# A change to a kernel

A Trainium2 kernel in raw Bass. Each change is traced through the code before it is run; then its result is given, and at the end why.

## The inputs

From the reference program:

~~~python
D_MODEL = 1024
BATCH = 1
SEQ = 256
DEPTH = 2
CHUNK = 64
PLE_DIM = 256
N_A_LAYERS = DEPTH // 2
N_B_LAYERS = DEPTH - N_A_LAYERS
N_DENSE = (DEPTH + 1) // 2
N_MOE = DEPTH // 2
RET_HEADS = 4
RET_QK_DIM = D_MODEL // RET_HEADS
RET_V_DIM = 2 * RET_QK_DIM
RET_QK_WIDTH = RET_HEADS * RET_QK_DIM
RET_V_WIDTH = RET_HEADS * RET_V_DIM
ROPE_BASE = 10000.0
ATT_HEADS = 16
ATT_HEAD_DIM = D_MODEL // ATT_HEADS
ATT_WIDTH = ATT_HEADS * ATT_HEAD_DIM
LEFT_CHUNKS = 8
BAND = (LEFT_CHUNKS + 1) * CHUNK
REL_CLIP = 256
N_REL = REL_CLIP + CHUNK
D_FF_DENSE = 2816
N_EXPERTS = 8
TOP_K = 2
D_FF_EXPERT = 3584
EPS = 1e-6
HEAD_DIM = 64
N_SB = 6
N_DSA = 6
N_IDX = 8
IDX_DIM = 64
TOPK_MAX = 256
N_HG = 4
HG_DK = 128
HG_DV = 64
D_FF = 4 * D_MODEL
ROPE_THETA = 500000.0
ROT_DIM = HEAD_DIM // 4
Q_BLOCK = 128
HG_CHUNK = 64
F_MIN = 1e-12
NEG = -1e30
W_SB = N_SB * HEAD_DIM
W_DSA = N_DSA * HEAD_DIM
W_HF = N_HG * HG_DK
W_HV = N_HG * HG_DV
IDX_SCALE = (IDX_DIM * N_IDX) ** -0.5
def setup_inputs(seed=0):
    out = dict(first_inputs(seed))
    for name, value in second_inputs(seed + 1).items():
        if name != "x":
            out[name + "_2"] = value
    return out
def setup_inputs(seed=0):
    import zlib
    import numpy as np
    out = dict(_drawn_inputs(seed))
    spreads = {}
    factors = {'norm_mix_2': 4.253,
     'qn_dsa_2': 8.0,
     'kn_dsa_2': 8.0,
     'hgrn_lb_2': 8.0,
     'hgrn_onorm_2': 8.0,
     'norm_mlp_2': 3.416}
    for name, (base, spread) in spreads.items():
        noise = np.random.default_rng([zlib.crc32(name.encode()), seed]).standard_normal(out[name].shape)
        drawn = base * np.exp(spread * noise) if base else spread * noise
        out[name] = __import__('jax').numpy.asarray(drawn.astype(out[name].dtype))
    for name, factor in factors.items():
        out[name] = (out[name] * factor).astype(out[name].dtype)
    return out
~~~

## The kernel

This version passes the check below. Parts that the changes do not touch are left out, as marked.

~~~python
from contextlib import ExitStack
import numpy as np
import concourse.bass as bass
from concourse import mybir
F32 = mybir.dt.float32
F32R = mybir.dt.float32r
I32 = mybir.dt.int32
U8 = mybir.dt.uint8
U32 = mybir.dt.uint32
ALU = mybir.AluOpType
ACT = mybir.ActivationFunctionType
AX = mybir.AxisListType
P = 128
S, D = 256, 1024
TT, KD = S // P, D // P
# ... lines 16 to 19 left out
HEADS_A, DH = 16, 64
# ... lines 21 to 24 left out
HEADS_S, HEADS_D, HEADS_I, HEADS_H = 6, 6, 8, 4
# ... lines 26 to 79 left out
    full = np.where(d >= 0, np.exp(np.maximum(d, 0)[None] * lg[:, None, None]), 0.0) * DK_R ** -0.5
# ... lines 81 to 89 left out
        self.m, self.count, self.turn, self.per = m, {}, None, {}
        self.used, self.rounded, self.limit = 0, 0, m.before_experts
    def up(self, sem, n=1):
        self.count[sem] = self.count.get(sem, 0) + n
        return n
    def at(self, sem, less=0):
        value = self.count.get(sem, 0) - less + (CREDIT if sem in self.m.credited else 0)
        if self.turn is not None and sem in self.per:
            return self.turn * self.per[sem] + value
        assert value > 0, sem
        return value
# ... lines 101 to 106 left out
        self.turn, self.per = turn, per
# ... lines 108 to 114 left out
        self.turn, self.per = None, {}
class TensorSide(Ledger):
# ... lines 117 to 122 left out
    def room(self, ring, after=0):
        return self.given(ring.full, self.count.get(ring.full, 0) + after - 1)
    def bank(self, ring, after=0):
        return self.m.ps[:, ring.banks[(self.count.get(ring.full, 0) + after) % 2], :]
# ... lines 127 to 140 left out
    def mm(self, out, lhsT, rhs, start=True, stop=True):
        return self.pe.matmul(out, lhsT, rhs, start=start, stop=stop, skip_group_check=True)
    def done_with(self, n=1):
        self.unreturned += n
    def give_back(self, ins):
        if self.unreturned:
            ins.then_inc(self.returned, self.up(self.returned, self.unreturned))
            self.unreturned = 0
# ... lines 149 to 156 left out
        self.full, self.drained, self.banks = full, drained, banks
# ... lines 158 to 161 left out
def rows(name, w, first, n):
    return [Slab(name, w, (first + c) * P, min(2, n - c), 0, D) for c in range(0, n, 2)]
# ... lines 164 to 220 left out
class Arena:
    def __init__(self, region, start=0):
        self.region, self.at = region, start
    def take(self, *dims, rows=P):
        n = int(np.prod(dims))
        view = self.region[0:rows, self.at:self.at + n]
        self.at += n
        assert self.at <= self.region.shape[1], self.at
        if len(dims) == 1:
            return view
        names = "abcd"[:len(dims)]
        return view.rearrange(f"p ({' '.join(names)}) -> p {' '.join(names)}",
                              **{k: d for k, d in zip(names, dims)})
ARENA = 25424
def place(nc, ctx):
# ... lines 236 to 245 left out
    m.xn = sb("xn", [P, TT, D])
# ... lines 247 to 259 left out
    m.arena = split_sb("arena", [P, ARENA])
# ... lines 261 to 271 left out
    m.vector_step = sem("vector_step")
# ... lines 273 to 279 left out
    m.a_drained = sem("a_drained")
    m.v_full = sem("v_full")
    m.v_drained = sem("v_drained")
    m.acc_full = sem("acc_full")
    m.acc_drained = sem("acc_drained")
# ... lines 285 to 299 left out
    m.logits = sem("logits")
# ... lines 301 to 313 left out
    m.gates_ready = sem("gates_ready")
# ... lines 315 to 348 left out
    m.ident = c("ident")
# ... lines 350 to 386 left out
    m.y = a.take(D)
# ... lines 388 to 403 left out
    a = Arena(m.arena)
    m.b_gate = a.take(TT, 3 * D)
    m.b_sqk = a.take(6, S)
# ... lines 407 to 412 left out
    m.turned = Arena(m.arena, a.at - 9 * S).take(9 * S)
    m.blocked = a.take(384)
    m.top8 = a.take(8)
    m.b_o = a.take(8, S)
# ... lines 417 to 419 left out
    m.mixed = Arena(m.arena, a.at).take(TT, D)
    m.b_q, m.b_f = a.take(HEADS_H, S), a.take(HEADS_H, S)
    start = a.at
    m.b_b, m.b_e = a.take(HEADS_H, S), a.take(HEADS_H, S)
    m.b_t = Arena(m.arena, a.at).take(TT, 584)
    m.b_w = [a.take(HEADS_H, S) for _ in range(2)] + [m.xn[:, 1, :].rearrange("p (h n) -> p h n", h=HEADS_H)]
    m.pairs2 = a.take(3, 512)
    a = Arena(m.arena, start)
    m.sp = [a.take(384) for _ in range(3)]
    m.score = a.take(384)
    m.left = [a.take(384) for _ in range(2)]
    a = Arena(m.arena, start)
    m.zs = [a.take(384) for _ in range(HEADS_S)]
    m.ss = [a.take(384) for _ in range(HEADS_S)]
    m.cum = a.take(384)
    a = Arena(m.arena, start - 2 * HEADS_H * S)
    m.pp = [a.take(384) for _ in range(3)]
    m.ppT = [a.take(384) for _ in range(2)]
    a = Arena(m.arena, start)
    m.d_s = [a.take(384) for _ in range(3)]
    m.d_p = [a.take(384) for _ in range(3)]
    m.d_pT = [a.take(384) for _ in range(2)]
    m.o_high_hg = m.b_on.rearrange("p t n -> p (t n)").rearrange("p (c n) -> p c n", c=2)
    m.o_high_sb = m.i_qT[:, 0:3, :]
    m.o_high_dsa = m.b_sqk[:, 0:3, :]
    m.level_words = sb("levels", [P, DEPTHS * P // 4], I32)
    m.levels = m.level_words.bitcast(U8).rearrange("p (m n) -> p m n", m=DEPTHS)
    m.reset = m.xn[:, 0, :]
# ... lines 448 to 451 left out
def vector_root(dve, L, m, n, width):
    dve.tensor_scalar(m.small[:, 16:16 + n], m.small[:, 0:n], 1.0 / width, EPS, ALU.mult, ALU.add).then_inc(
# ... lines 454 to 458 left out
def scalar_norm(act, L, m, casts=1, turned=True):
    act.activation(m.small[:, 185:186], m.eps, ACT.Sqrt)
    for t in range(TT):
# ... lines 462 to 465 left out
        act.activation(m.small[:, 32 + t:33 + t], m.small[:, t:t + 1], ACT.Sqrt, bias=m.eps, scale=1.0 / D).then_inc(
# ... lines 467 to 470 left out
    for t in range(TT if casts else 0):
        for half in range(2):
            act.wait_ge(m.n.drained, L.next(m.n.drained))
            for x, high in outs:
                at = (slice(None), slice(4 * half, 4 * half + 4), slice(t * P, (t + 1) * P))
# ... lines 476 to 481 left out
def vector_norm(dve, L, m, outs, keep=False):
    for t in range(TT):
        rstd = vector_rstd(dve, L, m, t)
        out, x = (m.xn[:, t, :], m.h[:, t, :]) if keep else (m.diag[:, t, :], m.ident)
        dve.tensor_scalar(out, x, rstd, None, ALU.mult).then_inc(m.xn_ready, L.up(m.xn_ready))
    at = lambda t, half: (slice(None), slice(4 * half, 4 * half + 4), slice(t * P, (t + 1) * P))
    for t in range(TT):
# ... lines 489 to 495 left out
        if not keep:
            for half in range(2):
                dve.wait_ge(m.cast, L.count.get(m.cast, 0) + (2 * t + half) * len(outs) + 1)
                _, x, high = outs[0]
                dve.tensor_tensor(as_rounded(m, x[at(t, half)]), x[at(t, half)], as_rounded(m, high[at(t, half)]),
                                  ALU.subtract).then_inc(m.parted, L.up(m.parted))
    if not keep:
        L.up(m.cast, 4 * len(outs))
    for _, x, high in outs[1:]:
        dve.wait_ge(m.cast, L.at(m.cast))
        for t in range(TT):
            for half in range(2):
                dve.tensor_tensor(as_rounded(m, x[at(t, half)]), x[at(t, half)], as_rounded(m, high[at(t, half)]),
                                  ALU.subtract).then_inc(m.parted, L.up(m.parted))
def tensor_norm(pe, L, m, keep=False):
    pe.wait_ge(m.acc_drained, L.sums_taken())
    for t in range(TT):
        pe.wait_ge(m.xn_ready, L.next(m.xn_ready))
        for half in range(2):
            pe.wait_ge(m.n.drained, L.room(m.n))
# ... lines 516 to 527 left out
def scalar_split(act, L, m, used=1):
    L.used += used
    while L.rounded < min(L.used + AHEAD, L.limit):
        n, slab = L.rounded, m.stream[L.rounded]
        act.wait_ge(m.landed[n % RING], 16 * (n // RING + 1))
        if n >= HIGHS:
            act.wait_ge(m.slabs_read, n - HIGHS + 1)
        size = slab.chunks * slab.width
        act.activation(as_rounded(m, m.highs[n % HIGHS][:, 0:size]), m.slots[n % RING][:, 0:size],
                       ACT.Copy).then_inc(m.rounded, 1)
        L.rounded += 1
def vector_lows(dve, L, m, used=1):
    L.used += used
    while L.rounded < min(L.used + AHEAD, L.limit):
        n, slab = L.rounded, m.stream[L.rounded]
        size = slab.chunks * slab.width
        slot = m.slots[n % RING][:, 0:size]
        dve.wait_ge(m.rounded, n + 1)
        dve.tensor_tensor(as_rounded(m, slot), slot,
                          as_rounded(m, m.highs[n % HIGHS][:, 0:size]), ALU.subtract).then_inc(
            m.slabs_split, 1)
        L.rounded += 1
def vector_split(dve, L, m, x, high):
    dve.tensor_copy(as_rounded(m, high), x).then_inc(m.vector_step, L.up(m.vector_step))
    dve.wait_ge(m.vector_step, L.at(m.vector_step))
    dve.tensor_tensor(as_rounded(m, x), x, as_rounded(m, high), ALU.subtract).then_inc(m.parted, L.up(m.parted))
# ... lines 554 to 557 left out
def tensor_tall(pe, L, m, name, x, ring):
    w = L.slab(name)
    pe.wait_ge(m.slabs_split, L.read)
    pe.wait_ge(ring.drained, L.room(ring))
    bank = L.bank(ring)
# ... lines 563 to 569 left out
def tensor_wide_first(pe, L, m, name, x, ring):
    w = [L.slab(name), L.slab(name)]
    n = w[0][0].shape[2]
    for t in range(TT):
        pe.wait_ge(m.parted, L.next(m.parted, 2))
        pe.wait_ge(ring.drained, L.room(ring))
        bank = L.bank(ring)
# ... lines 577 to 586 left out
def tensor_wide_tile(pe, L, m, w, t, x, ring):
    pe.wait_ge(ring.drained, L.room(ring))
    bank = L.bank(ring)
# ... lines 590 to 601 left out
def tensor_wide_quarter(pe, L, m, w, banks, half, t, x, ring):
    if t == 0:
        pe.wait_ge(m.slabs_split, L.read - 1 + half)
    if half == 0:
        pe.wait_ge(ring.drained, L.room(ring, t))
# ... lines 607 to 615 left out
def tensor_wide(pe, L, m, name, x, ring):
# ... lines 617 to 619 left out
    for half in range(2):
        pe.wait_ge(m.slabs_split, L.read - 1 + half)
        for t in range(TT):
            if half == 0:
                pe.wait_ge(ring.drained, L.room(ring, t))
# ... lines 625 to 631 left out
def tensor_rows(pe, L, m, name, x, chunks, first, last, by_tile=False):
# ... lines 633 to 650 left out
def tensor_out(pe, L, m, name, x, chunk, n, by_tile=False):
# ... lines 652 to 655 left out
def vector_add_acc(dve, L, m):
    for b in range(4):
        dve.wait_ge(m.acc_full, L.next(m.acc_full))
        part = m.h[:, b // 2, (b % 2) * 512:(b % 2 + 1) * 512]
        dve.tensor_tensor(part, part, m.ps[:, b, :], ALU.add).then_inc(m.acc_drained, L.up(m.acc_drained))
# ... lines 661 to 669 left out
    bank = L.filled(m.v)
    dve.tensor_copy(m.gain[:, 0:G_ROWS], bank[:, 0:G_ROWS]).then_inc(m.v.drained, L.up(m.v.drained))
    dve.wait_ge(m.v.drained, L.at(m.v.drained))
def vector_constants(dve, L, m):
# ... lines 674 to 684 left out
    for k, (out, quarter) in enumerate(((m.sin, 0.0), (m.cos, 0.25))):
        dve.tensor_scalar(t, ang, 1.0 / two_pi, quarter, ALU.mult, ALU.add).then_inc(m.vector_step, L.up(m.vector_step))
        dve.wait_ge(m.vector_step, L.at(m.vector_step))
        dve.tensor_scalar(t, t, magic, None, ALU.add).then_inc(m.vector_step, L.up(m.vector_step))
        dve.wait_ge(m.vector_step, L.at(m.vector_step))
        dve.tensor_scalar(turns, t, magic, None, ALU.subtract).then_inc(m.vector_step, L.up(m.vector_step))
        dve.wait_ge(m.vector_step, L.at(m.vector_step))
        dve.scalar_tensor_tensor(t, turns, -c1, ang, ALU.mult, ALU.add).then_inc(m.vector_step, L.up(m.vector_step))
        dve.wait_ge(m.vector_step, L.at(m.vector_step))
        dve.scalar_tensor_tensor(t, turns, -c2, t, ALU.mult, ALU.add).then_inc(m.vector_step, L.up(m.vector_step))
        dve.wait_ge(m.vector_step, L.at(m.vector_step))
        dve.scalar_tensor_tensor(t, turns, -c3, t, ALU.mult, ALU.add).then_inc(m.vector_step, L.up(m.vector_step))
        dve.wait_ge(m.vector_step, L.at(m.vector_step))
        dve.tensor_scalar(t, t, quarter * two_pi, 3.1415925, ALU.add, ALU.min).then_inc(
# ... lines 699 to 707 left out
def tensor_constants(pe, L, m):
    pe.wait_ge(m.consts_in, L.next(m.consts_in, 16))
    pe.wait_ge(m.gain_in, L.next(m.gain_in, 8 * 16))
    pe.wait_ge(m.v.drained, L.room(m.v))
    bank = L.bank(m.v)
    pe.transpose(bank[:, 0:G_ROWS], m.r_rows[0:G_ROWS, :], m.ident[0:G_ROWS, 0:G_ROWS]).then_inc(
        m.v.full, L.up(m.v.full))
def tensor_retention(pe, L, m):
# ... lines 716 to 720 left out
    for h in range(HEADS_R):
        if h == 0:
            pe.wait_ge(m.qk_ready, L.next(m.qk_ready, 2 * HEADS_R))
        pe.wait_ge(m.v.drained, L.room(m.v))
        bank = L.bank(m.v)
# ... lines 726 to 737 left out
    for h in range(HEADS_R):
        for t in range(TT):
            pe.wait_ge(m.v.drained, L.room(m.v))
            bank = L.bank(m.v)
            v = lambda j: m.r_v[:, j, h * DV_R:(h + 1) * DV_R]
            if t == 0:
                L.mm(bank, m.r_s[:, h, 0:P], v(0)).then_inc(m.v.full, L.up(m.v.full))
            else:
                L.mm(bank, m.r_s[:, h, P:S], v(0), True, False)
                L.mm(bank, m.r_s[:, h, S:S + P], v(1), False, True).then_inc(m.v.full, L.up(m.v.full))
    for t in range(TT):
# ... lines 749 to 751 left out
        for g in range(4):
            pe.wait_ge(m.v.drained, L.room(m.v))
# ... lines 754 to 786 left out
def vector_retention(dve, L, m):
    for h in range(2 * HEADS_R):
# ... lines 789 to 792 left out
        bank = L.filled(m.v).rearrange("p (c n) -> p c n", c=2)
        both = lambda table: table.unsqueeze(1).broadcast_to([P, 2, S])
        dve.tensor_tensor(m.r_m1, bank, both(m.cos), ALU.mult).then_inc(m.vector_step, L.up(m.vector_step))
        dve.wait_ge(m.vector_step, L.at(m.vector_step))
        dve.tensor_tensor(m.r_m2, bank, both(m.sin), ALU.mult).then_inc(m.v.drained, L.up(m.v.drained))
        dve.wait_ge(m.v.drained, L.at(m.v.drained))
        dve.tensor_tensor(out[:, k, :], m.r_m1[:, 0, :], m.r_m2[:, 1, :], ALU.subtract)
        dve.tensor_tensor(out[:, k + 1, :], m.r_m2[:, 0, :], m.r_m1[:, 1, :], ALU.add).then_inc(
# ... lines 801 to 807 left out
        bank = L.filled(m.v)
# ... lines 809 to 851 left out
        bank = L.filled(m.a)
# ... lines 853 to 862 left out
def vector_mlp(dve, L, m, steps, gated):
    for s in range(steps):
# ... lines 865 to 878 left out
        dve.tensor_tensor(as_rounded(m, x), x, as_rounded(m, high), ALU.subtract).then_inc(m.parted, L.up(m.parted))
# ... lines 880 to 884 left out
def tensor_embedding(pe, L, m, i):
    pe.wait_ge(m.p_in[i], L.next(m.p_in[i], 16))
    pe.wait_ge(m.v.drained, L.room(m.v))
    bank = L.bank(m.v)
    for t in range(TT):
        for c in range(2):
            at = (2 * c + t) * P
            ins = pe.transpose(bank[:, at:at + P], m.e_p[i][:, t, c * P:(c + 1) * P], m.ident)
            if t and c:
                ins.then_inc(m.v.full, L.up(m.v.full))
            else:
                L.give_back(ins)
# ... lines 897 to 901 left out
def scalar_ple(act, L, m):
    for g in range(2):
        scalar_split(act, L, m, 2)
        for t in range(TT):
            act.wait_ge(m.a.full, L.next(m.a.full))
            bank = L.filled(m.a)
            act.activation(m.e_gate[:, t, g * 512:(g + 1) * 512], bank, ACT.Sigmoid).then_inc(
                m.a.drained, L.up(m.a.drained))
    scalar_split(act, L, m)
def vector_ple(dve, L, m):
    dve.wait_ge(m.v.full, L.next(m.v.full))
    bank = L.filled(m.v)
# ... lines 914 to 916 left out
    for g in range(2):
        vector_lows(dve, L, m, 2)
    L.up(m.a.drained, 4)
    dve.wait_ge(m.a.drained, L.at(m.a.drained))
    vector_lows(dve, L, m)
    for b in range(4):
        dve.wait_ge(m.acc_full, L.next(m.acc_full))
        at = slice((b % 2) * 512, (b % 2 + 1) * 512)
# ... lines 925 to 927 left out
        dve.tensor_tensor(m.h[:, b // 2, at], m.h[:, b // 2, at], m.e_t, ALU.add).then_inc(
            m.vector_step, L.up(m.vector_step))
        dve.wait_ge(m.vector_step, L.at(m.vector_step))
        if b % 2:
            vector_h_ready(dve, L, m, b // 2)
TILE_KEYS = (slice(0, P), slice(P, 3 * P))
def tensor_scores(pe, L, m, q, k, ring):
    pe.wait_ge(ring.drained, L.room(ring))
# ... lines 936 to 941 stand in the diff
    for b in range(3):
        ins = pe.transpose(bank[:, b * P:(b + 1) * P], p[:, b * P:(b + 1) * P], m.ident)
        if b == 2:
            ins.then_inc(m.a.full, L.up(m.a.full))
        else:
            L.give_back(ins)
def tensor_values(pe, L, m, h, v, pT):
    pe.wait_ge(m.a.drained, L.room(m.a))
    bank = L.bank(m.a)
    rows = slice(DH * (h % 2), DH * (h % 2) + DH)
    L.mm(bank[rows, 0:S], v(0), pT[:, 0:S], True, False)
    L.mm(bank[rows, P:S], v(1), pT[:, S:S + P], False, True).then_inc(m.a.full, L.up(m.a.full))
def tensor_attention(pe, L, m, heads, q, k, v, p, pT, fill=None):
    for turn in range(heads + 3):
# ... lines 956 to 967 left out
def scalar_attention(act, L, m, heads, s, p, pT, out, fill=None):
    for turn in range(heads + 3):
        if fill is not None:
            fill(turn)
        if turn < heads:
            h = turn
            act.wait_ge(m.logits, L.next(m.logits))
            for t in range(TT):
                at = TILE_KEYS[t]
                ins = act.activation(p[h % 3][:, at], s[h % 3][:, at], ACT.Exp,
                                     bias=m.small[:, 84 + 2 * (h % 2) + t:85 + 2 * (h % 2) + t],
                                     accum_out=m.small[:, 88 + 2 * (h % 2) + t:89 + 2 * (h % 2) + t])
            ins.then_inc(m.exps, L.up(m.exps))
        scalar_turned(act, L, m, turn, heads, pT, out)
def scalar_turned(act, L, m, turn, heads, pT, out):
# ... lines 983 to 985 left out
        bank = L.filled(m.a)
        act.activation(pT[h % 2], bank[:, 0:384], ACT.Copy).then_inc(m.a.drained, L.up(m.a.drained))
    h = turn - 3
    if 0 <= h < heads:
        act.wait_ge(m.a.full, L.next(m.a.full))
        bank = L.filled(m.a)
        rows = slice(DH * (h % 2), DH * (h % 2) + DH)
        act.activation(out(h)[rows, :], bank[rows, 0:S], ACT.Copy).then_inc(m.a.drained, L.up(m.a.drained))
def vector_attention(dve, L, m, heads, s, p, bias, scale, fill=None):
    for turn in range(heads + 1):
        if fill is not None:
            fill(turn)
        if turn < heads:
# ... lines 999 to 1009 left out
            dve.tensor_scalar(low, top, -1.0, None, ALU.mult).then_inc(m.logits, L.up(m.logits))
# ... lines 1011 to 1021 left out
def tensor_band(pe, L, m):
# ... lines 1023 to 1031 left out
    rows = lambda h: slice(DH * (h % 2), DH * (h % 2) + DH)
# ... lines 1033 to 1036 left out
def scalar_band(act, L, m):
# ... lines 1038 to 1041 left out
        bank = L.filled(m.a)
# ... lines 1043 to 1049 left out
    for c in range(4):
        scalar_split(act, L, m)
        act.wait_ge(m.a.full, L.next(m.a.full))
        bank = L.filled(m.a)
        act.activation(two(m.a_q, c), bank, ACT.Copy, scale=DH ** -0.5).then_inc(m.a.drained, L.up(m.a.drained))
# ... lines 1055 to 1064 left out
        at = slice(4 * half, 4 * half + 4)
# ... lines 1066 to 1076 left out
        at = TILE_KEYS[t].start + width - keys
# ... lines 1078 to 1132 left out
def sync_experts(sp, m):
    fixed = ExpertRun(m, 0, FIXED)
    for pos, slab in enumerate(fixed.flat):
# ... lines 1136 to 1142 left out
        sp.dma_start(shaped_slab(slab[1], fixed.slot(pos)), expert_source(m.w, slice(e, e + 1), slab)).then_inc(
# ... lines 1144 to 1163 left out
def tensor_gather(pe, L, m, half, ring):
    pe.wait_ge(ring.drained, L.room(ring))
    bank = L.bank(ring)
# ... lines 1167 to 1175 left out
def tensor_scatter(pe, L, m):
    for b in range(4):
        pe.wait_ge(m.my.drained, L.room(m.my))
        bank = L.bank(m.my)
# ... lines 1180 to 1186 left out
def tensor_experts(pe, L, m):
    pe.wait_ge(m.n.drained, L.emptied(m.n))
    pe.wait_ge(m.small_in, L.next(m.small_in, 6 * 16))
    pe.wait_ge(m.v.drained, L.room(m.v))
    bank = L.bank(m.v)
# ... lines 1192 to 1199 left out
    pe.wait_ge(m.v.drained, L.room(m.v))
    bank = L.bank(m.v)
# ... lines 1202 to 1205 left out
    L.mm(bank[:, 16:24], m.c("ones"), m.chosen[:, 1, :], False, True).then_inc(m.v.full, L.up(m.v.full))
# ... lines 1207 to 1209 left out
    L.returned = m.m_read
# ... lines 1211 to 1215 left out
    L.returned = m.slabs_read
# ... lines 1217 to 1247 left out
def tensor_items(pe, L, m, run):
# ... lines 1249 to 1254 left out
    for g in range(steps + 1):
        item, s = g // STEPS_MOE, g % STEPS_MOE
        if g < steps:
            if s == 0:
                pe.wait_ge(m.m_xg, run.first + (item + 1))
            pe.wait_ge(m.ma.drained, L.room(m.ma))
# ... lines 1261 to 1264 left out
        if g:
            pe.wait_ge(m.mv.drained, L.emptied(m.mv))
            pe.wait_ge(m.my.drained, L.room(m.my))
# ... lines 1268 to 1277 left out
        if s == 2 and g < steps:
            pe.wait_ge(m.ma.drained, L.room(m.ma))
# ... lines 1280 to 1286 left out
        if g < steps:
            pe.wait_ge(m.mv.drained, L.room(m.mv))
            bank = L.bank(m.mv)
            for half in range(2):
                ins = tensor_expert_products(pe, L, m, run, (g, "up", half), [bank], x, m.xg, half == 0, half == 1)
# ... lines 1292 to 1346 left out
def scalar_experts(act, L, m):
# ... lines 1348 to 1350 left out
    act.wait_ge(m.logits, L.next(m.logits))
# ... lines 1352 to 1364 left out
    L.limit = len(m.stream)
    act.wait_ge(m.m_read, items * ITEM_SLABS)
    scalar_split(act, L, m, 0)
def vector_route(dve, L, m):
    dve.wait_ge(m.v.full, L.next(m.v.full))
    bank = L.filled(m.v)
# ... lines 1371 to 1378 left out
    dve.tensor_tensor(m.small[:, 108:110], m.top[:, :, 1], m.top[:, :, 0], ALU.subtract).then_inc(
# ... lines 1380 to 1388 left out
    dve.tensor_tensor(m.chosen, m.hot1, m.hot2, ALU.add).then_inc(m.weights_ready, L.up(m.weights_ready))
    dve.wait_ge(m.exps, L.next(m.exps))
    second = m.small[:, 110:112]
    dve.tensor_scalar(m.small[:, 116:118], second, 1.0, None, ALU.add).then_inc(m.vector_step, L.up(m.vector_step))
# ... lines 1393 to 1398 left out
    for t in range(TT):
# ... lines 1400 to 1402 left out
        dve.scalar_tensor_tensor(m.gates[:, t, :], m.hot2[:, t, :], m.small[:, 120 + t:121 + t],
                                 m.hot1[:, t, :], ALU.mult, ALU.add).then_inc(m.vector_step, L.up(m.vector_step))
        dve.wait_ge(m.vector_step, L.at(m.vector_step))
    dve.wait_ge(m.v.full, L.next(m.v.full))
    bank = L.filled(m.v)
# ... lines 1408 to 1417 left out
    dve.tensor_tensor_scan(m.rank, m.c("ones")[:, 0:16], m.over, 0.0, ALU.mult, ALU.add).then_inc(
# ... lines 1419 to 1426 left out
    for out, what in ((m.extra_e, "chunk_expert"), (m.extra_c, "chunk_less")):
        dve.tensor_tensor(m.hit2, m.hit, by_k(m.c(what)), ALU.mult).then_inc(m.vector_step, L.up(m.vector_step))
        dve.wait_ge(m.vector_step, L.at(m.vector_step))
        dve.tensor_reduce(out, m.hit2, AX.X, ALU.add).then_inc(m.vector_step, L.up(m.vector_step))
        dve.wait_ge(m.vector_step, L.at(m.vector_step))
    dve.tensor_tensor(m.same, m.extra_e.unsqueeze(2).broadcast_to([P, EXTRA, EXPERTS]),
                      m.c("expert").unsqueeze(1).broadcast_to([P, EXTRA, EXPERTS]), ALU.is_equal).then_inc(
                          m.vector_step, L.up(m.vector_step))
    dve.wait_ge(m.vector_step, L.at(m.vector_step))
    dve.tensor_scalar(m.seat[:, :, 0:EXPERTS], m.posm, -1.0, None, ALU.add).then_inc(m.vector_step, L.up(m.vector_step))
# ... lines 1437 to 1439 left out
    for t in range(TT):
        for out, what in ((m.seat, m.posm), (m.share, m.gates)):
# ... lines 1442 to 1444 left out
            dve.tensor_reduce(out[:, t, EXPERTS:ITEMS], m.spread, AX.X, ALU.add).then_inc(
# ... lines 1446 to 1448 left out
        dve.tensor_tensor(extra, extra, m.extra_c, ALU.subtract).then_inc(m.vector_step, L.up(m.vector_step))
        dve.wait_ge(m.vector_step, L.at(m.vector_step))
        dve.tensor_scalar(extra, extra, -1.0, None, ALU.add).then_inc(m.vector_step, L.up(m.vector_step))
# ... lines 1452 to 1458 left out
    dve.tensor_scalar(m.planf[:, ITEMS:ITEMS + 1], m.rank[:, 15:16], float(EXPERTS), None, ALU.add).then_inc(
        m.vector_step, L.up(m.vector_step))
    dve.tensor_scalar(m.planf[:, ITEMS + 1:ITEMS + 2], m.rank[:, 15:16], float(EXPERTS - 1), None, ALU.add).then_inc(
# ... lines 1462 to 1470 left out
def vector_gathered(dve, L, m, item):
    for half, ring in ((0, m.mv), (1, m.my)):
        dve.wait_ge(ring.full, L.next(ring.full))
        bank = L.filled(ring).rearrange("p (c n) -> p c n", c=4)
# ... lines 1475 to 1481 left out
    dve.tensor_tensor(as_rounded(m, m.xg_low), m.xg, as_rounded(m, m.xg_high), ALU.subtract).then_inc(m.m_xg, 1)
def vector_scattered(dve, L, m):
    for b in range(4):
        dve.wait_ge(m.my.full, L.next(m.my.full))
        bank = L.filled(m.my)
        part = m.h[:, b // 2, (b % 2) * 512:(b % 2 + 1) * 512]
        dve.tensor_tensor(part, part, bank, ALU.add).then_inc(m.my.drained, L.up(m.my.drained))
def vector_expert_lows(dve, m, run, splits):
    for k in splits:
        slot = run.slot(run.split[k])
        dve.wait_ge(m.m_rounded, run.first * ITEM_SPLITS + (k + 1))
        dve.tensor_tensor(as_rounded(m, slot), slot, as_rounded(m, run.high(k)), ALU.subtract).then_inc(m.m_split, 1)
def vector_items(dve, L, m, run):
    steps = run.n * STEPS_MOE
    for g in range(steps + 1):
        item, s = g // STEPS_MOE, g % STEPS_MOE
        lows = run.splits(run.groups[g + 1]) if g < steps else []
        if g:
# ... lines 1500 to 1502 left out
            dve.tensor_tensor(as_rounded(m, m.m_h_low).rearrange("p c n -> p (c n)"), bank,
                              as_rounded(m, m.m_h_high).rearrange("p c n -> p (c n)"), ALU.subtract).then_inc(
# ... lines 1505 to 1541 left out
    L.limit = len(m.stream)
# ... lines 1543 to 1555 left out
def tensor_turn(pe, L, m, blocks, ring=None):
    ring = ring or m.v
    pe.wait_ge(ring.drained, L.room(ring))
    bank = L.bank(ring)
# ... lines 1560 to 1565 left out
def tensor_level(pe, L, m, level):
# ... lines 1567 to 1571 left out
    for t in range(TT if level else 1):
        rows, cols = (slice(t * P, (t + 1) * P),) * 2 if level else (slice(0, P), slice(P, S))
        pe.wait_ge(m.v.drained, L.room(m.v))
        bank = L.bank(m.v)
        for h in range(HEADS_H):
            ins = L.mm(bank[:, h * P:(h + 1) * P], left[:, h, rows], right[:, h, cols])
            if h == HEADS_H - 1:
                ins.then_inc(m.v.full, L.up(m.v.full))
            else:
                L.give_back(ins)
def tensor_mixer(pe, L, m, layer):
    x = parts(m, m.xT, m.xT_high)
    rows = lambda h: slice(DH * (h % 2), DH * (h % 2) + DH)
# ... lines 1585 to 1597 left out
    for heads in INDEX_GROUPS:
        for h in heads:
            tensor_scores(pe, L, m, m.i_qT[rows(h), h // 2, :], m.i_kT[rows(h), :], m.a)
# ... lines 1601 to 1612 left out
    bank = L.bank(m.v)
    for t in range(TT):
        for h in range(HEADS_H):
            out = bank[:, t * 256 + h * DH:t * 256 + (h + 1) * DH]
            v = lambda j: m.b_hig[:, j, h * DH:(h + 1) * DH]
            at = slice(h * P, (h + 1) * P)
            if t == 0:
                L.mm(out, m.pairs2[:, 0, at], v(0))
            else:
                L.mm(out, m.pairs2[:, 2, at], v(0), True, False)
                ins = L.mm(out, m.pairs2[:, 1, at], v(1), False, True)
                if h == HEADS_H - 1:
                    ins.then_inc(m.v.full, L.up(m.v.full))
# ... lines 1626 to 1632 stand in the diff
            tensor_wide_tile(pe, L, m, w, h // 2, x, m.a)
    pe.wait_ge(m.o_ready, L.next(m.o_ready))
    tensor_turn(pe, L, m, block(m.b_on, 0) + block(m.b_on, 1))
    pe.wait_ge(m.parted, L.next(m.parted))
    tensor_out(pe, L, m, "2.hg", parts(m, m.b_o[:, 0:2, :], m.o_high_hg), 0, 2)
    for turn in range(HEADS_S + 1):
        if turn < HEADS_S:
# ... lines 1640 to 1642 left out
        if h >= 0:
            pe.wait_ge(m.a.drained, L.emptied(m.a, int(turn < HEADS_S)))
            tensor_values(pe, L, m, h, lambda t: m.b_sv[:, t, h * DH:(h + 1) * DH], m.ppT[h % 2])
    def sum_sticks(turn):
        if turn == 1:
            pe.wait_ge(m.parted, L.next(m.parted))
            tensor_out(pe, L, m, "2.sb", parts(m, m.b_o[:, 2:5, :], m.o_high_sb), 0, 3)
    tensor_attention(pe, L, m, HEADS_D, lambda h: m.d_qT[rows(h), h // 2, :], lambda h: m.d_kT[rows(h), :],
                     lambda h, t: m.b_dqkv[:, t, 448:512], m.d_p, m.d_pT, sum_sticks)
    pe.wait_ge(m.parted, L.next(m.parted))
    tensor_out(pe, L, m, "2.dsa", parts(m, m.b_o[:, 5:8, :], m.o_high_dsa), 0, 3)
# ... lines 1654 to 1660 left out
def scalar_gate(act, L, m, block, t, func):
    act.wait_ge(m.a.full, L.next(m.a.full))
    bank = L.filled(m.a)
    act.activation(m.b_gate[:, t, block * 512:(block + 1) * 512], bank, func).then_inc(
# ... lines 1665 to 1669 left out
        bank = L.filled(m.a)
        act.activation(out[:, t, :], bank[:, 0:out.shape[2]], ACT.Copy).then_inc(m.a.drained, L.up(m.a.drained))
def scalar_queries(act, L, m, c):
    scalar_split(act, L, m)
    act.wait_ge(m.a.full, L.next(m.a.full))
    bank = L.filled(m.a)
    if c != 1:
        act.activation(m.b_sqk[:, 2 * c:2 * c + 2, :].rearrange("p c n -> p (c n)"), bank, ACT.Copy,
                       scale=DH ** -0.5 if c == 0 else 1.0).then_inc(m.a.drained, L.up(m.a.drained))
    else:
        act.activation(m.b_sqk[:, 2, :], bank[:, 0:S], ACT.Copy, scale=DH ** -0.5)
        act.activation(m.b_sqk[:, 3, :], bank[:, S:2 * S], ACT.Copy).then_inc(m.a.drained, L.up(m.a.drained))
def scalar_levels(act, L, m):
# ... lines 1683 to 1685 left out
    for t in range(TT):
        scalar_gate(act, L, m, GATE_ORDER[1], t, ACT.Sigmoid)
# ... lines 1688 to 1700 left out
def scalar_sticks(act, L, m):
    for h in range(HEADS_S):
        act.wait_ge(m.a.full, L.next(m.a.full))
        bank = L.filled(m.a)
        act.activation(m.zs[h], bank[:, 0:384], ACT.Copy).then_inc(m.a.drained, L.up(m.a.drained))
        act.wait_ge(m.a.drained, L.at(m.a.drained))
        act.activation(m.ss[h], m.zs[h], ACT.Abs).then_inc(m.scalar_step, L.up(m.scalar_step))
        act.wait_ge(m.scalar_step, L.at(m.scalar_step))
        act.activation(m.ss[h], m.ss[h], ACT.Exp, scale=-1.0).then_inc(m.scalar_step, L.up(m.scalar_step))
        if h == 0:
            scalar_root(act, L, m, 8)
        if h % 2 and h // 2 < TT:
            scalar_gate(act, L, m, GATE_ORDER[5], h // 2, ACT.Copy)
            scalar_split(act, L, m)
# ... lines 1715 to 1732 stand in the diff
    for out in (m.b_dqkv[:, :, 0:512], m.b_idx[:, :, 0:512], m.b_idx[:, :, 512:584]):
        scalar_tokens(act, L, m, out)
    for c in range(4):
        scalar_split(act, L, m)
        act.wait_ge(m.a.full, L.next(m.a.full))
        bank = L.filled(m.a)
        out, func = (m.b_q, ACT.Silu) if c < 2 else (m.b_f, ACT.Sigmoid)
# ... lines 1740 to 1746 left out
        bank = L.filled(m.a)
# ... lines 1748 to 1754 left out
                act.wait_ge(m.picked, L.next(m.picked))
            act.activation(m.sp[h % 3], bank[:, 0:384], ACT.Relu).then_inc(m.a.drained, L.up(m.a.drained))
        scalar_queries(act, L, m, c)
    L.up(m.picked, 3)
    scalar_tokens(act, L, m, m.b_sv)
    scalar_split(act, L, m, 2)
# ... lines 1761 to 1771 stand in the diff
            act.wait_ge(m.a.full, L.next(m.a.full))
            bank = L.filled(m.a).rearrange("p (c n) -> p c n", c=4)
            at = (slice(None), slice(4 * half, 4 * half + 4), slice(t * P, (t + 1) * P))
            act.activation(as_rounded(m, m.xT_high[at]), bank, ACT.Copy).then_inc(m.cast, L.up(m.cast))
            L.up(m.a.drained)
    scalar_split(act, L, m, 4)
def vector_rope(dve, L, m, x, groups):
    table = lambda name: m.c(name).rearrange("p (t n) -> p t n", t=TT).unsqueeze(2).broadcast_to([P, TT, groups, 8])
# ... lines 1780 to 1786 left out
    dve.tensor_tensor(x1, part[0], part[1], ALU.subtract).then_inc(m.vector_step, L.up(m.vector_step))
    dve.wait_ge(m.vector_step, L.at(m.vector_step))
    dve.tensor_tensor(x2, part[2], part[3], ALU.add).then_inc(m.vector_step, L.up(m.vector_step))
    dve.wait_ge(m.vector_step, L.at(m.vector_step))
def vector_sparse_inputs(dve, L, m, layer):
    x = m.b_dqkv[:, :, 0:448].rearrange("p t (g n) -> p t g n", n=DH)
    flat = m.b_t.rearrange("p t n -> p (t n)")[:, 0:TT * 448]
    square = flat.rearrange("p (t g n) -> p t g n", t=TT, n=DH)
    dve.tensor_tensor(square, x, x, ALU.mult).then_inc(m.vector_step, L.up(m.vector_step))
    dve.wait_ge(m.vector_step, L.at(m.vector_step))
    dve.tensor_reduce(m.small[:, 0:14], flat.rearrange("p (g n) -> p g n", n=DH), AX.X, ALU.add).then_inc(
        m.vector_step, L.up(m.vector_step))
    dve.wait_ge(m.vector_step, L.at(m.vector_step))
    rstd = vector_root(dve, L, m, 14, DH)
    vector_lows(dve, L, m)
    each = rstd.rearrange("p (t g) -> p t g", t=TT).unsqueeze(3).broadcast_to([P, TT, 7, DH])
    dve.tensor_tensor(x, x, each, ALU.mult).then_inc(m.vector_step, L.up(m.vector_step))
    dve.wait_ge(m.vector_step, L.at(m.vector_step))
    for t in range(TT):
        q = x[:, t, 0:6, :]
        dve.tensor_tensor(q, q, m.qn[:, layer, :].unsqueeze(1).broadcast_to([P, 6, DH]), ALU.mult).then_inc(
# ... lines 1808 to 1813 left out
    vector_lows(dve, L, m)
    vector_rope(dve, L, m, m.b_idx[:, :, 0:576].rearrange("p t (g n) -> p t g n", n=DH), 9)
# ... lines 1816 to 1818 left out
    for out, k in ((m.dkk, m.b_dqkv[:, :, 384:448]), (m.ikk, m.b_idx[:, :, 512:576])):
        for t in range(TT):
            ins = dve.tensor_copy(out[:, t, :].rearrange("p (a n) -> p a n", a=2),
                                  k[:, t, :].unsqueeze(1).broadcast_to([P, 2, DH]))
    ins.then_inc(m.idx_ready, L.up(m.idx_ready))
def vector_lower_bounds(dve, L, m, layer):
# ... lines 1825 to 1828 left out
    dve.tensor_tensor(e, logit, top.unsqueeze(1).broadcast_to([P, 2, 4]), ALU.subtract).then_inc(
        m.logits, L.up(m.logits))
    dve.wait_ge(m.exps, L.next(m.exps))
    dve.tensor_tensor(top, e[:, 0, :], e[:, 1, :], ALU.add).then_inc(m.vector_step, L.up(m.vector_step))
# ... lines 1833 to 1835 left out
    dve.tensor_tensor(e, e, top.unsqueeze(1).broadcast_to([P, 2, 4]), ALU.mult).then_inc(
# ... lines 1837 to 1839 left out
    if layer == 0:
        dve.tensor_tensor(lb, e[:, 0, :], e[:, 0, :], ALU.subtract).then_inc(m.vector_step, L.up(m.vector_step))
        dve.wait_ge(m.vector_step, L.at(m.vector_step))
    else:
        dve.tensor_tensor(lb, e[:, 0, :], e[:, 1, :], ALU.add).then_inc(m.vector_step, L.up(m.vector_step))
        dve.wait_ge(m.vector_step, L.at(m.vector_step))
        dve.tensor_tensor(lb, lb, e[:, 0, :], ALU.subtract).then_inc(m.vector_step, L.up(m.vector_step))
        dve.wait_ge(m.vector_step, L.at(m.vector_step))
    dve.tensor_scalar(rest, lb, -1.0, 1.0, ALU.mult, ALU.add).then_inc(m.vector_step, L.up(m.vector_step))
    dve.wait_ge(m.vector_step, L.at(m.vector_step))
    return lb, rest
def vector_exponents(dve, L, m, level):
    half = HALVES[level]
    if level < 2:
# ... lines 1854 to 1856 left out
        if level == 0:
            dve.tensor_tensor(e[:, :, 0, :], total(0), b[:, :, 0, :], ALU.subtract).then_inc(
# ... lines 1859 to 1881 left out
        bank = L.filled(m.v)
# ... lines 1883 to 1886 left out
        bank = L.filled(m.v).rearrange("p (h n) -> p h n", h=HEADS_H)
# ... lines 1888 to 1899 left out
def vector_recurrence(dve, L, m, layer, lb, rest):
    levels = len(HALVES)
    reset = m.reset
    for h in range(HEADS_H):
        dve.tensor_scalar(m.b_f[:, h, :], m.b_f[:, h, :], rest[:, h:h + 1], lb[:, h:h + 1], ALU.mult, ALU.add).then_inc(
# ... lines 1905 to 1907 left out
    dve.tensor_scalar(m.b_f, m.b_f, -1.0, 1.0, ALU.mult, ALU.add).then_inc(m.vector_step, L.up(m.vector_step))
# ... lines 1909 to 1912 left out
    dve.tensor_tensor_scan(flat(m.b_b), reset, flat(m.b_e), 0.0, ALU.mult, ALU.add).then_inc(
# ... lines 1914 to 1934 left out
    bank = L.filled(m.v)
# ... lines 1936 to 1941 left out
    dve.tensor_reduce(m.small[:, 0:8], square.rearrange("p (g n) -> p g n", n=DH), AX.X, ALU.add).then_inc(
# ... lines 1943 to 1945 left out
    vector_lows(dve, L, m)
    groups = on.rearrange("p (g n) -> p g n", n=DH)
    dve.tensor_tensor(groups, groups, rstd.unsqueeze(2).broadcast_to([P, 8, DH]), ALU.mult).then_inc(
        m.vector_step, L.up(m.vector_step))
    dve.wait_ge(m.vector_step, L.at(m.vector_step))
    dve.tensor_tensor(groups, groups, m.onorm[:, layer, :].unsqueeze(1).broadcast_to([P, 8, DH]), ALU.mult).then_inc(
# ... lines 1952 to 1954 left out
def on_diagonal(buf):
    return buf.rearrange("p (b n) -> p b n", n=P)[:, ::2, :]
def vector_pick_keys(dve, L, m):
    for heads in INDEX_GROUPS:
        for h in heads:
            dve.wait_ge(m.a.drained, L.next(m.a.drained))
            for t in range(TT):
                at = TILE_KEYS[t]
# ... lines 1963 to 1965 left out
                else:
                    ins = dve.scalar_tensor_tensor(m.score[:, at], m.sp[h % 3][:, at], gate, m.score[:, at],
                                                   ALU.mult, ALU.add)
# ... lines 1969 to 1971 left out
        vector_lows(dve, L, m)
    diag = on_diagonal(m.score)
    both = lambda name: m.c(name).unsqueeze(1).broadcast_to([P, 2, P])
    dve.tensor_tensor(diag, diag, both("causal"), ALU.mult).then_inc(m.vector_step, L.up(m.vector_step))
    dve.wait_ge(m.vector_step, L.at(m.vector_step))
    dve.tensor_tensor(diag, diag, both("neg_causal"), ALU.add).then_inc(m.vector_step, L.up(m.vector_step))
    dve.wait_ge(m.vector_step, L.at(m.vector_step))
    for t in range(TT):
        at = TILE_KEYS[t]
        now = m.score[:, at]
        for r in range(TOPK // 8):
            if t and r == TOPK // 16:
                vector_lows(dve, L, m)
# ... lines 1985 to 1989 left out
            now = then
        dve.tensor_scalar(m.blocked[:, at], now, PICKED, NEG, ALU.not_equal, ALU.mult).then_inc(
            m.vector_step, L.up(m.vector_step))
        dve.wait_ge(m.vector_step, L.at(m.vector_step))
        vector_lows(dve, L, m, 2 - t)
    diag = on_diagonal(m.blocked)
# ... lines 1996 to 2009 stand in the diff
            ins = dve.tensor_tensor_scan(m.cum[:, at][:, ::-1], m.ones2[:, 0:P * (t + 1)],
# ... lines 2011 to 2021 stand in the diff
        dve.wait_ge(m.acc_full, L.next(m.acc_full))
        at = slice((b % 2) * 512, (b % 2 + 1) * 512)
        gate = m.b_gate[:, b // 2, branch * D + at.start:branch * D + at.stop]
        out = m.mixed[:, b // 2, at]
        if first:
            dve.tensor_tensor(out, m.ps[:, b, :], gate, ALU.mult).then_inc(m.acc_drained, L.up(m.acc_drained))
        else:
            dve.tensor_tensor(gate, m.ps[:, b, :], gate, ALU.mult).then_inc(m.acc_drained, L.up(m.acc_drained))
            dve.wait_ge(m.acc_drained, L.at(m.acc_drained))
            dve.tensor_tensor(out, out, gate, ALU.add).then_inc(m.vector_step, L.up(m.vector_step))
            dve.wait_ge(m.vector_step, L.at(m.vector_step))
            if last and b % 2:
                dve.memset(m.small[:, 181 + b // 2:182 + b // 2], 0.0).then_inc(m.mixed_ready, L.up(m.mixed_ready))
def vector_mixer(dve, L, m, layer):
    lb, rest = vector_lower_bounds(dve, L, m, layer)
    vector_recurrence_fields(dve, L, m)
    for _ in range(3):
        vector_lows(dve, L, m, 2)
# ... lines 2040 to 2042 left out
    for _ in range(2):
        vector_lows(dve, L, m)
# ... lines 2045 to 2047 left out
        bank = L.filled(m.v)
        width = 512 if n < 4 else 256
        dve.tensor_copy(turned[:, 512 * n:512 * n + width], bank[:, 0:width]).then_inc(m.v.drained, L.up(m.v.drained))
    for _ in range(2):
        vector_lows(dve, L, m)
# ... lines 2053 to 2055 left out
    vector_lows(dve, L, m)
    dve.wait_ge(m.v.full, L.next(m.v.full))
    bank = L.filled(m.v)
    dve.tensor_copy(m.b_o[:, 0:2, :].rearrange("p c n -> p (c n)"), bank).then_inc(m.v.drained, L.up(m.v.drained))
    dve.wait_ge(m.v.drained, L.at(m.v.drained))
    vector_split(dve, L, m, m.b_o[:, 0:2, :], m.o_high_hg)
# ... lines 2062 to 2069 stand in the diff
            vector_lows(dve, L, m)
    vector_attention(dve, L, m, HEADS_D, m.d_s, m.d_p, lambda h, t: m.blocked[:, TILE_KEYS[t]], DH ** -0.5, lows_ahead)
    dve.wait_ge(m.gates_ready, L.next(m.gates_ready, 2))
    vector_mix(dve, L, m, 0, False)
# ... lines 2074 to 2080 stand in the diff
            dve.wait_ge(m.cast, L.next(m.cast))
            L.up(m.a.drained)
            bank = m.ps[:, m.a.banks[(L.count[m.a.drained] - 1) % 2], :].rearrange("p (c n) -> p c n", c=4)
            at = (slice(None), slice(4 * half, 4 * half + 4), slice(t * P, (t + 1) * P))
            dve.tensor_tensor(as_rounded(m, m.xT[at]), bank, as_rounded(m, m.xT_high[at]), ALU.subtract).then_inc(
# ... lines 2086 to 2092 stand in the diff
        m = place(nc, ctx)
        m.w = w
        m.stream, m.before_experts = weight_stream(w)
        block = ctx.enter_context(nc.Block())
        @block.sync
        def _(sp):
# ... lines 2099 to 2192 left out
def sync_first_loads(sp, m):
# ... lines 2194 to 2196 left out
    at = 0
# ... lines 2198 to 2209 left out
    sp.dma_start(m.cos.bitcast(I32), w["positions"].broadcast_to([P, S])).then_inc(m.pos_in, 16)
# ... lines 2211 to 2253 left out
~~~

## The check

Each version is built for the chip and then run in the instruction-level simulator with its race detector on. The run must end, and the outputs must be finite and agree with the reference within bounds. A version can fail by a data race, a semaphore race, a deadlock, NaN or inf, wrong values, a read of memory that it has not written, or a refusal by the build. The simulator fills memory that was never written with NaN and refuses most reads of bytes that still belong to an earlier tile.

## Change 1, to the kernel above

~~~diff
--- before.py
+++ after.py
@@ -936,6 +936,15 @@
     bank = L.bank(ring)
     L.give_back(L.mm(bank[:, TILE_KEYS[0]], q[:, 0:P], k[:, 0:P]))
     L.mm(bank[:, TILE_KEYS[1]], q[:, P:S], k[:, 0:S]).then_inc(ring.full, L.up(ring.full))
+def tensor_stick_scores(pe, L, m, h):
+    rows = slice(DH * (h % 2), DH * (h % 2) + DH)
+    q, k = m.b_sqk[rows, h // 2, :], m.b_sqk[rows, 3 + h // 2, :]
+    pe.wait_ge(m.a.drained, L.room(m.a))
+    bank = L.bank(m.a)
+    L.give_back(L.mm(bank[:, TILE_KEYS[0]], q[:, 0:P], k[:, 0:P], True, False))
+    L.give_back(L.mm(bank[:, 0:P], m.ident, m.c("neg_strict"), False, True))
+    L.give_back(L.mm(bank[:, TILE_KEYS[1]], q[:, P:S], k[:, 0:S], True, False))
+    L.mm(bank[:, 2 * P:3 * P], m.ident, m.c("neg_strict"), False, True).then_inc(m.a.full, L.up(m.a.full))
 def tensor_turn_probs(pe, L, m, p):
     pe.wait_ge(m.a.drained, L.room(m.a))
     bank = L.bank(m.a)
@@ -1626,7 +1635,7 @@
                 else:
                     L.give_back(ins)
     for h in range(HEADS_S):
-        tensor_scores(pe, L, m, m.b_sqk[rows(h), h // 2, :], m.b_sqk[rows(h), 3 + h // 2, :], m.a)
+        tensor_stick_scores(pe, L, m, h)
         if h == 1:
             w = [L.slab("2.gate"), L.slab("2.gate")]
         if h % 2 and h // 2 < TT:
@@ -1715,18 +1724,15 @@
     act.wait_ge(m.scalar_step, L.at(m.scalar_step))
     for h in range(HEADS_S):
         act.activation(m.ss[h], m.ss[h], ACT.Ln, bias=1.0).then_inc(m.logf2, L.up(m.logf2))
-    scalar_split(act, L, m)
-    act.wait_ge(m.a.drained, L.at(m.a.drained))
-    for t in range(TT):
-        act.activation(m.b_gate[:, t, 0:2 * D], m.b_gate[:, t, 0:2 * D], ACT.Sigmoid).then_inc(
-            m.gates_ready, L.up(m.gates_ready))
+    gates_in = L.at(m.a.drained)
     for turn in range(HEADS_S + 2):
         if turn < HEADS_S:
             act.wait_ge(m.logits, L.next(m.logits))
             act.activation(m.pp[turn % 3], m.ss[turn], ACT.Exp).then_inc(m.sticks, L.up(m.sticks))
-        if turn == 4:
+        if turn in (2, 5):
             scalar_split(act, L, m)
         scalar_turned(act, L, m, turn + 1, HEADS_S, m.ppT, lambda h: m.b_o[:, 2 + h // 2, :])
+    return gates_in
 def scalar_mixer(act, L, m, layer):
     act.wait_ge(m.logits, L.next(m.logits))
     act.activation(m.small[:, 140:148], m.small[:, 140:148], ACT.Exp).then_inc(m.exps, L.up(m.exps))
@@ -1761,11 +1767,16 @@
     for t in range(TT):
         scalar_gate(act, L, m, GATE_ORDER[0], t, ACT.Sigmoid)
     scalar_levels(act, L, m)
-    scalar_sticks(act, L, m)
-    def split_ahead(turn):
+    gates_in = scalar_sticks(act, L, m)
+    def between(turn):
+        if turn == 2:
+            act.wait_ge(m.a.drained, gates_in)
+            for t in range(TT):
+                act.activation(m.b_gate[:, t, 0:2 * D], m.b_gate[:, t, 0:2 * D], ACT.Sigmoid).then_inc(
+                    m.gates_ready, L.up(m.gates_ready))
         if turn == 3:
             scalar_split(act, L, m)
-    scalar_attention(act, L, m, HEADS_D, m.d_s, m.d_p, m.d_pT, lambda h: m.b_o[:, 5 + h // 2, :], split_ahead)
+    scalar_attention(act, L, m, HEADS_D, m.d_s, m.d_p, m.d_pT, lambda h: m.b_o[:, 5 + h // 2, :], between)
     scalar_split(act, L, m, 2)
     for t in range(TT):
         for half in range(2):
@@ -1996,14 +2007,10 @@
     dve.tensor_tensor(diag, diag, both("neg_causal"), ALU.add).then_inc(m.vector_step, L.up(m.vector_step))
     dve.wait_ge(m.vector_step, L.at(m.vector_step))
 def vector_stick(dve, L, m):
-    both = lambda name: m.c(name).unsqueeze(1).broadcast_to([P, 2, P])
     for h in range(HEADS_S):
         dve.wait_ge(m.logf2, L.next(m.logf2))
         z, s = m.zs[h], m.ss[h]
         dve.scalar_tensor_tensor(s, z, 0.0, s, ALU.max, ALU.add).then_inc(m.vector_step, L.up(m.vector_step))
-        dve.wait_ge(m.vector_step, L.at(m.vector_step))
-        dve.tensor_tensor(on_diagonal(s), on_diagonal(s), both("before"), ALU.mult).then_inc(
-            m.vector_step, L.up(m.vector_step))
         dve.wait_ge(m.vector_step, L.at(m.vector_step))
         for t in range(TT):
             at = TILE_KEYS[t]
@@ -2011,11 +2018,8 @@
                                          s[:, at][:, ::-1], 0.0, ALU.mult, ALU.add)
         ins.then_inc(m.vector_step, L.up(m.vector_step))
         dve.wait_ge(m.vector_step, L.at(m.vector_step))
-        dve.tensor_tensor(s, z, m.cum, ALU.subtract).then_inc(m.vector_step, L.up(m.vector_step))
-        dve.wait_ge(m.vector_step, L.at(m.vector_step))
-        dve.tensor_tensor(on_diagonal(s), on_diagonal(s), both("neg_strict"), ALU.add).then_inc(
-            m.logits, L.up(m.logits))
-        if h in (1, 4):
+        dve.tensor_tensor(s, z, m.cum, ALU.subtract).then_inc(m.logits, L.up(m.logits))
+        if h == 3:
             vector_lows(dve, L, m)
 def vector_mix(dve, L, m, branch, first, last=False):
     for b in range(4):
@@ -2062,8 +2066,10 @@
     vector_lows(dve, L, m)
     vector_stick(dve, L, m)
     L.up(m.a.drained, 2 + 5 * 2 + 2 + HEADS_S + 2 * HEADS_S)
+    dve.wait_ge(m.a.drained, L.at(m.a.drained) - 2 * HEADS_S)
+    vector_mix(dve, L, m, 2, True)
+    vector_lows(dve, L, m)
     dve.wait_ge(m.a.drained, L.at(m.a.drained))
-    vector_mix(dve, L, m, 2, True)
     vector_split(dve, L, m, m.b_o[:, 2:5, :], m.o_high_sb)
     def lows_ahead(turn):
         if turn == 3:
@@ -2074,7 +2080,7 @@
     L.up(m.a.drained, 2 * HEADS_D)
     dve.wait_ge(m.a.drained, L.at(m.a.drained))
     vector_split(dve, L, m, m.b_o[:, 5:8, :], m.o_high_dsa)
-    vector_lows(dve, L, m, 2)
+    vector_lows(dve, L, m)
     vector_mix(dve, L, m, 1, False, True)
     for t in range(TT):
         for half in range(2):
@@ -2086,7 +2092,7 @@
                 m.a.drained, 1)
         dve.wait_ge(m.a.drained, L.at(m.a.drained))
         dve.memset(m.small[:, 179 + t:180 + t], 0.0).then_inc(m.parted, L.up(m.parted))
-    vector_lows(dve, L, m, 4)
+    vector_lows(dve, L, m, 5)
     vector_add_acc(dve, L, m)
 def build(nc, w, out):
     with ExitStack() as ctx:
~~~

### Trace

1. Hunks in diff order.
 - New `tensor_stick_scores`: four matmuls into one bank of ring `m.a`, using `m.b_sqk`, `m.ident` and `m.c("neg_strict")`; it increments `m.a.full` once.
 - `tensor_mixer`: the stick loop calls it.
 - `scalar_sticks`: one split, the wait on `m.a.drained` and two sigmoids over `m.b_gate[:, t, 0:2*D]` leave; the split at turn 4 becomes splits at turns 2 and 5; `gates_in` is returned.
 - `scalar_mixer`: the sigmoids move to turn 2 of the sparse attention, behind a wait on `gates_in`.
 - `vector_stick`: the multiply by `before` and the add of `neg_strict` go, with their two waits; `m.logits` moves onto the subtract; lows at h in (1, 4) become h == 3.
 - `vector_mixer`: `vector_mix(dve, L, m, 2, True)` moves ahead of the full wait on `m.a.drained`, behind a wait 2 * HEADS_S = 12 lower; lows are redistributed.

2. Does the second `start=True` spoil the first group in the bank? Order: q·k onto columns 0:128 (start), identity onto 0:128 (no start), q·k onto 128:384 (start), identity onto 256:384 (no start). By the Trainium skill's PSUM page, a first-matmul flag clears the bits of the whole bank but not the data. The first group is already complete then, and TensorE matmuls finish in program order. The third matmul sets the bits of columns 128:384, so the fourth adds. The values are right.

3. Is the mask placed alike? `on_diagonal` takes blocks 0 and 2 of 384, which is columns 0:128 and 256:384, the same columns. The identity product returns `neg_strict` with queries on partitions, as the scores are. `m.ident` and the constants already feed PE after its wait on `m.consts_in`. The operands lie in SBUF and the output stays within one 2 KiB bank (384 * 4 = 1536 bytes).

4. Does the mask give the same arithmetic? The fill of `neg_strict` is on an unprinted line; with a large finite negative such as the file's NEG = -1e30, z is -1e30 at a masked place. ACT computes Abs, Exp(-1e30) = 0, then Ln(0 + 1) = 0. DVE computes max(z, 0) + 0 = 0, which is what multiplying by `before` gave. The scan adds 0, z - cum stays near -1e30, and Exp gives 0. No infinity appears under that fill.

5. The removed waits in `vector_stick`: the first `scalar_tensor_tensor` still increments `vector_step` and is waited on before the scan reads `s`; the scan's last increment is waited on before the subtract. The subtract itself now raises `m.logits`, and ACT waits for that before `act.activation(m.pp[turn % 3], m.ss[turn], ACT.Exp)`. The next head's scan overwrites `m.cum`, but only after that head's own `vector_step` wait, and DVE is FIFO behind the subtract. That wait is on an instruction issued after the subtract, so nothing new is exposed.

6. Do the split counts balance? ACT in the sticks: before, 1 + 1; now turns 2 and 5 of range(8), also 2. DVE: before, 2 in the stick + 2 + 4 = 8; now 1 + 1 after the mix + 1 + 5 = 8. At h = 3 DVE waits for a rounding made by ACT at turn 2, which needs `logits` only for heads 0 to 2, already raised. At turn 5 ACT needs head 5's logits, which DVE raises without waiting for that split. AHEAD is unprinted, so the exact slab numbers stay open; no cycle shows in the printed lines.

7. The delayed sigmoids: `gates_in` is the value of the removed wait. ACT reaches it after its twelve drains in `scalar_turned`, so the threshold was passed long before. Columns 0:2048 of each tile are read by DVE in `vector_mix(..., 0, False)` only after `m.gates_ready` is waited for two counts. Branch 2 reads columns 2048:3072, outside the sigmoid. That part is ordered.

8. What may `vector_mix(2, True)` touch when it starts early? It executes `dve.tensor_tensor(out, m.ps[:, b, :], gate, ALU.mult)` with `out = m.mixed[:, b // 2, at]`. Its gate data is covered by the reduced wait, which includes every drain before the twelve turned-probability and value drains. Whose bytes is `m.mixed`?

9. Placement: `m.mixed = Arena(m.arena, a.at).take(TT, D)` takes 2048 words at base B = `a.at` without moving `a`. Then `m.b_q, m.b_f` take 1024 words each from the same B, so `start` = B + 2048. Later `a = Arena(m.arena, start - 2 * HEADS_H * S)` begins at B + 2048 - 2*4*256 = B. Hence `m.pp[0..2]` occupy B to B+1152 and `m.ppT[0..1]` B+1152 to B+1920. They lie inside `m.mixed`, B to B+2048.

10. Who still uses pp and ppT then? ACT writes `m.pp[turn % 3]` at turns 0 to 5; PE transposes it; ACT copies into `pT[h % 2]` in `scalar_turned`, and PE reads `m.ppT[h % 2]` in `tensor_values`. The twelve drains cover six transposes and six value products. The old wait for the full `L.at(m.a.drained)` stood before the mix and so came after all of them. The new threshold, `L.at(m.a.drained) - 2 * HEADS_S`, covers none of the twelve.

11. Could another wait close it? `vector_mix` first waits on `m.acc_full`. In `tensor_mixer`, `tensor_out(pe, L, m, "2.hg", ...)` precedes `for turn in range(HEADS_S + 1)`, so that semaphore rises before PE starts the stick turns. DVE's last act before the mix is raising head 5's `m.logits`. That permits ACT to write pp[2] (B+768 to B+1152) only afterwards, and DVE waits on nothing ACT does next.

12. Concrete collision: after head 5, DVE at b = 0 writes B to B+512 and at b = 1 B+512 to B+1024, overlapping pp[2]'s B+768 to B+1152. ACT's Exp of head 5 writes pp[2], released by the same logits increment. No semaphore joins the two in either direction. At b = 2 the write to B+1024 to B+1536 meets ppT[0] at B+1152, which PE still reads for late heads. The following `vector_lows` comes after the writes, and the full drain wait comes later still.

13. Remaining place: `m.d_s` and `m.d_p` overlay zs and ss from `start`, but the sparse attention still follows the full drain wait, so that reuse keeps its guard. `vector_split` of `m.b_o[:, 2:5, :]` also stays behind it.

14. The masked matmul and the gate deferral hold by the lines above. The moved mix writes `m.mixed` over live pp and ppT with no ordering, on every schedule, since head 5's Exp and the mix are concurrent by construction. Corrupted probabilities would follow as wrong values, but the detector should meet the unordered accesses first. The forecast is a data race in SBUF.

Verdict before the run: it fails with a data race (chance of passing: 4 in 100).

### Result

The version failed with a data race.

~~~text
RaceCondition: Single-core race (core 0)
WRITE(arena) without proper synchronization with prior op READ(arena) which is PE instruction #8918, but this WRITE is only synchronized with PE instructions through #8907.
Prior Instruction I-11715 :  PE Matmult wait:S[a_drained]>=128 out=[dt.float32@ps_set+2560:[[4096, 128], [1, 128]]] in=[dt.float32@const_set:[[1101, 128], [1, 128]], dt.float32@arena_set+17688:[[25424, 128], [1, 128]]] start_tensor_calc=True stop_tensor_calc=True is_transpose=True tile_size=(128, 128) tile_position=(0, 0) 
Current Instruction I-21898 : DVE TensorTensor wait:S[acc_full]>=21 out=[dt.float32@arena_set+17688:[[25424, 128], [1, 512]]] in=[dt.float32@ps_set:[[4096, 128], [1, 512]], dt.float32@arena_set+2048:[[25424, 128], [1, 512]]] op=AluOpType.mult  update:S[acc_drained]++1
~~~

## Trying a fix

Steps 9 to 12 found this: B is 17688. DVE's mix writes 512 words there after `acc_full` 21 and is synchronized with PE only through #8907; PE #8918 transposes `m.pp[0]` there. The early mix needs `m.pp` and `m.ppT` outside `m.mixed`; `m.xn` holds 2048 words, they need 1920.

~~~diff
--- before.py
+++ after.py
@@ -433,5 +433,5 @@
     m.ss = [a.take(384) for _ in range(HEADS_S)]
     m.cum = a.take(384)
-    a = Arena(m.arena, start - 2 * HEADS_H * S)
+    a = Arena(m.xn[:, :, :].rearrange("p t n -> p (t n)"))
     m.pp = [a.take(384) for _ in range(3)]
     m.ppT = [a.take(384) for _ in range(2)]
~~~

The mix then shares no bytes with the stick probabilities. The recurrence's users of `m.xn`, `m.reset` and `m.b_w[2]`, are likely finished before DVE raises the stick logits on which ACT waits, and later writers follow DVE's full drain wait. The risks are another view of `m.xn` on a left-out line, and the redistributed slab splits, whose AHEAD is unprinted and which the race may have hidden. A pass is more likely than not. Chance of passing: 76 in 100.

The patched version passed the check.

The pass confirms that the early mix can stand once `m.pp` and `m.ppT` lie off `m.mixed`; the patched version was not run on a chip. The patch cures the fault, adds no wait and gives up no part of the change. The forecast guessed at left-out uses of `m.xn` and the unprinted AHEAD; the run raised no fault there. The moved splits and deferred gates were not tested alone. Putting the full drain wait back ahead of the mix would restore the order too, but would give up the early mix.

## Why change 1 failed

The rule, from the message: a write must be ordered behind earlier reads of the same bytes by another engine. Before the change, the full `L.at(m.a.drained)` wait ahead of the mix supplied that order. Lowering it by the twelve turned-probability and value drains removed it.

A chip could be harmed (not run): the Trainium skill says engines are unsynchronised except by semaphores, so probabilities could be overwritten before PE reads them.

The trace in hindsight. The forecast was right. Steps 9 and 10 decided it: the base arithmetic that puts `pp` and `ppT` inside `m.mixed`, and the threshold that "covers none of the twelve". Step 11 correctly dismissed `acc_full`, and the message shows that very wait. Two side remarks are loose: in step 7 `vector_mix(..., 0, False)` reads only columns 0:1024 of each tile and the later branch 1 mix reads 1024:2048, and in step 13 `m.d_s` and `m.d_p` fill exactly the words of `zs`, while it is `m.d_pT` that lies on `ss`. Neither changes the ordering those steps conclude.

Step 12 names head 5's Exp into pp[2] at B+768 and PE's reads of ppT[0] at B+1152; the reported pair is earlier in the range, a PE transpose of pp[0] against the mix at b = 0. The failing run does not test the masked matmuls or gate deferral; the patched version's pass covers them together, in the simulator only. Step 6 rested on the unprinted AHEAD and step 4 on an unprinted fill.

To carry over. When an operation is moved ahead of a full drain wait, work out the arena base of its output and list every buffer sharing those words; every earlier access to those words by another engine must still be ordered before the moved write, by the lowered threshold or by another wait, unless the buffers are placed apart.
